# A change to a kernel

A Trainium2 kernel in Tile. Each change is traced through the code before it is run; then its result is given, and at the end why.

## The inputs

From the reference program:

~~~python
D_MODEL = 1024
BATCH = 1
SEQ = 1024
DEPTH = 1
CHUNK = 64
D_MIX = D_MODEL
CONV_WIDTH = D_MIX // 2
CONV_GROUPS = 8
CONV_K = 3
HGRN_WIDTH = D_MIX - CONV_WIDTH
HGRN_HEADS = 4
HGRN_DK = HGRN_WIDTH // HGRN_HEADS
HGRN_DV = HGRN_WIDTH // HGRN_HEADS
N_PROJ_SLOTS = 7
PROJ_WIDTH = 3 * CONV_WIDTH + 4 * HGRN_WIDTH
MEM_LEN = 256
XATTN_HEADS = 4
XATTN_HEAD_DIM = D_MODEL // XATTN_HEADS
N_GROUPS = 4
EXPERTS_PER_GROUP = 4
N_EXPERTS = N_GROUPS * EXPERTS_PER_GROUP
TOPK_IN_GROUP = 2
D_EXPERT = D_MODEL // 2
EPS = 1e-6
kernel_name = "hymba_conv_hgrn2_xattn_hiermoe_block"
_drawn_inputs = setup_inputs
def setup_inputs(seed: int = 0) -> dict:
    key = jax.random.key(seed)
    ks = jax.random.split(key, 24)
    f32 = jnp.float32
    def nrm(k, shape, scale):
        return jax.random.normal(k, shape, f32) * scale
    def gain(k, shape):
        return 1.0 + 0.02 * jax.random.normal(k, shape, f32)
    return {
        "x": jax.random.normal(ks[0], (BATCH, SEQ, D_MODEL), f32),
        "mem": jax.random.normal(ks[1], (BATCH, MEM_LEN, D_MODEL), f32),
        "mix_norm": gain(ks[2], (DEPTH, D_MODEL)),
        "w_in": nrm(ks[3], (DEPTH, D_MODEL, PROJ_WIDTH), D_MODEL ** -0.5),
        "conv_w": nrm(ks[4], (DEPTH, CONV_K, CONV_WIDTH), CONV_K ** -0.5),
        "hgrn_lb": jax.random.normal(ks[5], (DEPTH + 1, HGRN_WIDTH), f32),
        "hgrn_norm": gain(ks[6], (DEPTH, HGRN_WIDTH)),
        "w_out": nrm(ks[7], (DEPTH, D_MIX, D_MODEL), D_MIX ** -0.5),
        "xattn_norm": gain(ks[8], (DEPTH, D_MODEL)),
        "mem_norm": gain(ks[9], (DEPTH, D_MODEL)),
        "w_q": nrm(ks[10], (DEPTH, D_MODEL, D_MODEL), D_MODEL ** -0.5),
        "w_kv": nrm(ks[11], (DEPTH, D_MODEL, 2 * D_MODEL), D_MODEL ** -0.5),
        "w_o": nrm(ks[12], (DEPTH, D_MODEL, D_MODEL), D_MODEL ** -0.5),
        "ffn_norm": gain(ks[13], (DEPTH, D_MODEL)),
        "w_group": nrm(ks[14], (DEPTH, D_MODEL, N_GROUPS), D_MODEL ** -0.5),
        "b_group": nrm(ks[15], (DEPTH, N_GROUPS), 0.01),
        "w_expert": nrm(ks[16], (DEPTH, D_MODEL, N_EXPERTS), D_MODEL ** -0.5),
        "b_expert": nrm(ks[17], (DEPTH, N_EXPERTS), 0.01),
        "w_gate": nrm(ks[18], (DEPTH, N_EXPERTS, D_MODEL, D_EXPERT), D_MODEL ** -0.5),
        "w_up": nrm(ks[19], (DEPTH, N_EXPERTS, D_MODEL, D_EXPERT), D_MODEL ** -0.5),
        "w_down": nrm(ks[20], (DEPTH, N_EXPERTS, D_EXPERT, D_MODEL), D_EXPERT ** -0.5),
        "final_norm": gain(ks[21], (D_MODEL,)),
    }
def setup_inputs(seed=0):
    import zlib
    import numpy as np
    out = dict(_drawn_inputs(seed))
    spreads = {}
    factors = {'hgrn_norm': 3.512,
     'xattn_norm': 7.599,
     'mem_norm': 8.0,
     'ffn_norm': 2.733,
     'b_group': 64.0,
     'b_expert': 24.082,
     'final_norm': 7.539}
    for name, (base, spread) in spreads.items():
        noise = np.random.default_rng([zlib.crc32(name.encode()), seed]).standard_normal(out[name].shape)
        drawn = base * np.exp(spread * noise) if base else spread * noise
        out[name] = __import__('jax').numpy.asarray(drawn.astype(out[name].dtype))
    for name, factor in factors.items():
        out[name] = (out[name] * factor).astype(out[name].dtype)
    return out
~~~

## The kernel

This version passes the check below. Parts that the changes do not touch are left out, as marked.

~~~python
from collections import deque
from contextlib import ExitStack
import concourse.bass as bass
import concourse.tile as tile
from concourse import mybir
from concourse._compat import with_exitstack
F32 = mybir.dt.float32
F32R = mybir.dt.float32r
BF16 = mybir.dt.bfloat16
I32 = mybir.dt.int32
U32 = mybir.dt.uint32
U8 = mybir.dt.uint8
AF = mybir.ActivationFunctionType
ALU = mybir.AluOpType
AX = mybir.AxisListType
PE = mybir.EngineType.PE
ACT = mybir.EngineType.Activation
DVE = mybir.EngineType.DVE
PSUM = bass.MemoryType.PSUM
POOL = mybir.EngineType.Pool
DRAM = bass.MemoryType.DRAM
P = 128
T = 1024
D = 1024
NT = T // P
ND = D // P
HALF = 512
M = 256
NH = 4
NE = 16
DE = 512
EPS = 1e-6
N_SLOTS = 48
STEP = 1.5 * 2.0 ** 30
RAW = 8
ORDER = [4 * g + j for j in range(4) for g in range(4)]
LEVELS = (1, 2, 4, 8, 16, 32, 64)
ALIGNED = 16
NM = 4
V_MIX, V_XAT, V_MEM, V_FFN, V_CONV, V_LB, V_HN = 0, 8, 16, 24, 32, 44, 52
V_N = 56
C_BASE = 3 * P
C_PCOL = C_BASE + NE
C_BLANK = C_PCOL + NT
C_BIAS = C_BLANK + 1
C_NEVER = C_BIAS + 24
C_WR = C_NEVER + NT * 8
C_N = C_WR + ND * 24
MODES = "ABABABAB"
START = 12
FILL = 2
LAG = 2
class Slots:
    def __init__(self, pool, prefix, n, shape):
        self.pool, self.prefix, self.shape = pool, prefix, list(shape)
        self.free = deque(range(n))
        self.held = {}
    def get(self, dt=F32, shape=None):
        i = self.free.popleft()
        t = self.pool.tile(list(shape or self.shape), dt, tag=f"{self.prefix}{i}", bufs=1, name=f"{self.prefix}{i}")
        self.held[id(t)] = (i, t)
        return t
    def put(self, *tiles):
        for t in tiles:
            self.free.append(self.held.pop(id(t))[0])
    def left(self):
        return len(self.free)
@with_exitstack
def block_kernel(ctx: ExitStack, tc: tile.TileContext, A):
    nc = tc.nc
    act, dve, pool, pe, sp = nc.scalar, nc.vector, nc.gpsimd, nc.tensor, nc.sync
    HS = [slice(0, HALF), slice(HALF, T)]
    cut = lambda i: slice(i * P, (i + 1) * P)
    const = ctx.enter_context(tc.tile_pool(name="const", bufs=1))
    small = ctx.enter_context(tc.tile_pool(name="small", bufs=2))
    slots = Slots(ctx.enter_context(tc.tile_pool(name="slots", bufs=1)), "s", N_SLOTS, (P, T))
    banks = Slots(ctx.enter_context(tc.tile_pool(name="banks", bufs=1, space=PSUM)), "b", 8, (P, HALF))
    half = Slots(ctx.enter_context(tc.tile_pool(name="half", bufs=1)), "h", 3, (P, HALF))
    dram = ctx.enter_context(tc.tile_pool(name="dram", bufs=1, space=DRAM))
    now = [0.0]
    sides = []
    def spent(ns):
        now[0] += ns
    def side(gen, wait=0.0):
        s = [now[0] + wait, gen]
        sides.append(s)
        return s
    def step(s):
        try:
            gap = next(s[1])
            s[0] = now[0] + gap
            return True
        except StopIteration:
            sides.remove(s)
            return False
    def advance(ns):
        spent(ns)
        for s in list(sides):
            if s in sides and now[0] >= s[0]:
                step(s)
    def finish(s):
        while s in sides:
            step(s)
    ident = const.tile([P, P], F32, name="ident")
    vecs = const.tile([P, V_N], F32, name="vecs")
    ones = const.tile([P, P], F32, name="ones")
    warm = const.tile([P, 1], F32, name="warm")
    mhalf = const.tile([P, 8], F32, name="mhalf")
    tri_b = const.tile([P, P], BF16, name="tri_b")
    ones_b = const.tile([P, P], BF16, name="ones_b")
    base_b = const.tile([P, NE], BF16, name="base_b")
# ... lines 112 to 116 left out
    def busy(ps, n, after=None):
        for i in range(n):
            pe.matmul(ps[:, i % 2 * M:(i % 2 + 1) * M], ones_b if after is None else after, ones.bitcast(BF16),
                      start=True, stop=True)
    NX = T + P
    y_dram = dram.tile([8, P, T], F32, name="y_dram")
    h3d = dram.tile([NX, D], F32, name="h3d")
    acd = dram.tile([NX, D], F32, name="acd")
    def split_hi(hi, src, scale=None):
        if scale is None:
            act.copy(hi, src)
        else:
            act.activation(hi, src, AF.Copy, scale=scale)
    def split_lo(hi, lo, src, scale=None, eng=None):
        if scale is None:
            (eng or dve).tensor_tensor(lo, src, hi.bitcast(F32), op=ALU.subtract)
        else:
            dve.scalar_tensor_tensor(lo, src, scale, hi.bitcast(F32), op0=ALU.mult, op1=ALU.subtract)
    def split(hi, lo, src, scale=None):
        split_hi(hi, src, scale)
        split_lo(hi, lo, src, scale)
    def rstd_cols(out, ss, n):
        w = ss.shape[1]
        pool.tensor_scalar(out, ss, 1.0 / n, EPS, op0=ALU.mult, op1=ALU.add)
        pool.tensor_tensor(out, out, mhalf[:, 0:w], op=ALU.pow)
    class Stream:
        def __init__(self):
            self.jobs, self.flying, self.ready, self.half = deque(), deque(), {}, None
            self.limit, self.reserve, self.clock, self.depth, self.whole = 3, 0, 0.0, 2, False
            self.n, self.pooled, self.raw = 0, (), None
        def add(self, key, src, scale=None):
            self.jobs.append((key, src, scale))
        def load(self):
            while self.jobs and len(self.flying) < self.depth and (self.raw or self.raw is None and slots.left() > self.reserve):
                key, src, scale = self.jobs.popleft()
                w = slots.get() if self.raw is None else self.raw.popleft()
                sp.dma_start(w, src)
                self.clock = max(self.clock, now[0] + 2000.0) + 1500.0
                self.flying.append((key, w, scale, self.clock))
        def high(self):
            key, w, scale, _ = self.flying.popleft()
            hi, lo = slots.get(F32R), slots.get(F32R)
            split_hi(hi, w, scale)
            self.half = (key, w, scale, hi, lo)
        def low(self):
            key, w, scale, hi, lo = self.half
            self.half = None
            self.n += 1
            split_lo(hi, lo, w, scale, pool if self.n % 12 in self.pooled else dve)
            self.spare(w)
            self.ready[key] = (hi, lo)
            self.load()
        def spare(self, *ws):
            if self.raw is None:
                slots.put(*ws)
            else:
                self.raw.extend(ws)
        def run(self):
            while True:
                self.load()
                if self.half:
                    self.low()
                    yield 0.0
                elif (self.flying and (self.whole or now[0] >= self.flying[0][3]) and len(self.ready) < self.limit
                        and slots.left() >= 2 + self.reserve):
                    self.high()
                    if self.whole:
                        self.low()
                        yield 0.0
                    else:
                        yield 1200.0
                else:
                    yield 0.0
        def get(self, key):
            while key not in self.ready:
                self.load()
                if not self.half:
                    self.high()
                self.low()
            return self.ready[key]
        def drop(self, key):
            slots.put(*self.ready.pop(key))
    W = Stream()
    side(W.run())
    def products(ps, lh, ll, rh, rl, first, last):
        pe.matmul(ps, lh, rh, start=first, stop=False)
        pe.matmul(ps, lh, rl, start=False, stop=False)
        pe.matmul(ps, ll, rh, start=False, stop=last)
    def transposes(src, half):
        pt = banks.get()
        for c in range(4):
            pe.transpose(pt[:, cut(c)], src[:, cut(half * 4 + c)], ident)
        spent(440)
        return pt
    CB, CC, CX, HQ, HF, HI, HG = 0, 4, 8, 12, 16, 20, 24
    SEQ = [CC, CX, CB]
# ... lines 213 to 217 left out
    def load_x(k):
        xr = slots.get()
        for hs in HS:
            sp.dma_start(xr[:, hs], A["xT"][:, k, hs])
        xh[k], xl[k] = slots.get(F32R), slots.get(F32R)
        return xr
    def split_x(k, xr):
        for hs in HS:
            split(xh[k][:, hs], xl[k][:, hs], xr[:, hs], vecs[:, V_MIX + k:V_MIX + k + 1])
        slots.put(xr)
# ... lines 228 to 233 left out
    def load_w0(c):
        for i in SEQ[:2]:
            sp.dma_start(w0[i][0][:, c], A["w_in"][i][:, c])
    def split_w0(c):
        for i in SEQ[:2]:
            w, hi, lo = w0[i]
            split(hi[:, c], lo[:, c], w[:, c])
# ... lines 241 to 268 left out
    ssx = const.tile([P, NT], F32, name="ssx")
    rx = const.tile([P, NT], F32, name="rx")
    rbc = slots.get()
    lb = const.tile([P, 4], F32, name="lb")
    oml = const.tile([P, 4], F32, name="oml")
# ... lines 274 to 277 left out
    def begin():
        mx = small.tile([P, 4], F32, name="mx")
        e0 = small.tile([P, 4], F32, name="e0")
        e1 = small.tile([P, 4], F32, name="e1")
# ... lines 282 to 323 left out
    def proj_mm(ps, i, k, hf):
        wh, wl = W.ready[("in", i)]
        products(ps, wh[:, cut(k)], wl[:, cut(k)], xh[k][:, HS[hf]], xl[k][:, HS[hf]], k == 0, k == ND - 1)
# ... lines 327 to 350 left out
        cw = lambda tap: vecs[:, V_CONV + tap * 4 + j:V_CONV + tap * 4 + j + 1]
# ... lines 352 to 381 left out
        def gates():
            act.activation(f, z, AF.Sigmoid)
            yield 1300.0
            act.activation(k, z, AF.Sigmoid, scale=-1.0)
            slots.put(z)
            dve.tensor_scalar(f, f, oml[:, c], lb[:, c], op0=ALU.mult, op1=ALU.add)
            yield 1300.0
            dve.tensor_scalar(k, k, oml[:, c], None, op0=ALU.mult)
# ... lines 390 to 395 left out
        def silu():
            act.activation(sg, gg, AF.Sigmoid)
            yield 1300.0
            dve.tensor_tensor(gg, gg, sg, op=ALU.mult)
            slots.put(sg)
# ... lines 401 to 405 left out
    def hgrn(h, f, k, q, vt, gg):
# ... lines 407 to 430 left out
        for li, w in enumerate(LEVELS):
# ... lines 432 to 435 left out
            for c in range(NT):
# ... lines 437 to 439 left out
                else:
                    for b in range(64 // w):
                        n, p = c * 64 // w + b, 2 * b * w
                        pe.matmul(pl[p:p + w, c * w:(c + 1) * w], k4[:, n, 0, :], q4[:, n, 1, :], start=True, stop=True)
            spent(1712 if w < ALIGNED else 880)
            tv = tot[:, 0:2 * nb].rearrange("p (n two) -> p n two", two=2)
            dve.tensor_tensor(k4[:, :, 0, :], k4[:, :, 0, :], tv[:, :, 1:2].to_broadcast([P, nb, w]), op=ALU.mult)
            dve.tensor_tensor(q4[:, :, 1, :], q4[:, :, 1, :], tv[:, :, 0:1].to_broadcast([P, nb, w]), op=ALU.mult)
            nt_ = slots.get(F32, (P, HALF))
            dve.tensor_tensor(nt_[:, 0:nb], tv[:, :, 0], tv[:, :, 1], op=ALU.mult)
            if w < ALIGNED:
                dve.copy_predicated(sc.rearrange("p (n w) -> p n w", w=2 * w)[:, :, w:2 * w],
                                    masks[:, li * HALF:(li + 1) * HALF].rearrange("p (n w) -> p n w", w=w),
                                    pl.rearrange("p (n w) -> p n w", w=w))
            else:
                for p in range(0, P, 2 * w):
                    act.copy(sc[p:p + w].rearrange("p (c t) -> p c t", t=P)[:, :, p + w:p + 2 * w],
# ... lines 457 to 462 left out
        for hf in range(2):
            pt = transposes(k, hf)
            act.copy(kn[:, HS[hf]], pt)
            banks.put(pt)
            yield 1300.0
        slots.put(k)
        S = slots.get()
        for hf in range(2):
            pv = banks.get()
            for c in range(4 - hf):
                cs = cut(hf * 4 + c)
                pe.matmul(pv[:, cut(c)], kn[:, cs], vn[:, cs], start=True, stop=True)
            spent(880)
            for c in range(4 - hf):
                i = hf * 4 + c
                if i == 0:
                    dve.tensor_copy(S[:, cut(0)], pv[:, cut(0)])
                else:
                    dve.scalar_tensor_tensor(S[:, cut(i)], S[:, cut(i - 1)], tot[:, i:i + 1], pv[:, cut(c)],
                                             op0=ALU.mult, op1=ALU.add)
# ... lines 483 to 487 left out
        sso = small.tile([P, NT], F32, tag="sso", name="sso")
        ro = small.tile([P, NT], F32, tag="ro", name="ro")
        po = []
        for hf in range(2):
            po.append(banks.get())
            for c in range(4):
                i = hf * 4 + c
                pe.matmul(po[hf][:, cut(c)], sc[:, cut(i)], vn[:, cut(i)], start=True, stop=(i == 0))
                if i > 0:
                    pe.matmul(po[hf][:, cut(c)], q[:, cut(i)], S[:, cut(i - 1)], start=False, stop=True)
            spent(1750)
            for c in range(4):
# ... lines 500 to 512 left out
        for hf in range(2):
            pt = transposes(on, hf)
            dve.scalar_tensor_tensor(y[:, HS[hf]], pt, vecs[:, V_HN + h:V_HN + h + 1], gg[:, HS[hf]],
                                     op0=ALU.mult, op1=ALU.mult)
            banks.put(pt)
            yield 1300.0
        slots.put(on, gg)
# ... lines 520 to 526 left out
    for h in range(4):
        st = hgrn_inputs(h)
        if hs_ is not None:
            finish(hs_)
        hs_ = side(hgrn(h, *st))
# ... lines 532 to 544 left out
    for e in range(8):
        W.add(("o", e), A["w_o"][e])
    for s, e in enumerate(ORDER):
        for k in range(ND):
            W.add(("gu", e, k), A["w_gu"][e, k])
        if s > 0:
            for k in range(4):
                W.add(("dn", ORDER[s - 1], k), A["w_dn"][ORDER[s - 1], k])
    for k in range(4):
        W.add(("dn", ORDER[-1], k), A["w_dn"][ORDER[-1], k])
    mt = []
    def memory():
        ms = [slots.get() for _ in range(2)]
        mr = [slots.get() for _ in range(2)]
        ssm = small.tile([P, 2], F32, name="ssm")
        rm = small.tile([P, 2], F32, name="rm")
        rmb = const.tile([P, M], F32, name="rmb")
        dg = const.tile([P, M], F32, name="dg")
# ... lines 563 to 572 left out
        for i in range(2):
            dve.tensor_scalar(dg[:, cut(i)], ident, rm[:, i:i + 1], None, op0=ALU.mult)
        yield 1300.0
        pr = banks.get()
        pe.matmul(pr[:, 0:M], ones, dg, start=True, stop=True)
        spent(430)
        act.copy(rmb, pr[:, 0:M])
        banks.put(pr)
        yield 1300.0
        for i in range(2):
# ... lines 583 to 585 left out
            for k in range(4):
                ks = slice(k * M, (k + 1) * M)
                split(hi[:, ks], lo[:, ks], mr[i][:, ks], vecs[:, V_MEM + 4 * i + k:V_MEM + 4 * i + k + 1])
                yield 400.0
            slots.put(mr[i])
# ... lines 591 to 600 left out
    def kv_part(i, e, lo):
        key = (i, e // 4, lo)
        if key not in kvt:
            kvt[key] = slots.get(F32R)
        return kvt[key][:, (e % 4) * M:(e % 4 + 1) * M]
    for i in range(16):
# ... lines 607 to 610 left out
        ps = banks.get()
# ... lines 612 to 615 left out
        W.drop(("kv", i))
        split(kv_part(i // 8, i % 8, 0), kv_part(i // 8, i % 8, 1), ps[:, 0:M])
        banks.put(ps)
    for m_ in mt:
# ... lines 620 to 622 left out
    ss2 = const.tile([P, NT], F32, name="ss2")
    r2 = const.tile([P, NT], F32, name="r2")
# ... lines 625 to 627 left out
    def transposed(src, out, kill=False):
        hi, lo = slots.get(F32R), slots.get(F32R)
        out.append((hi, lo))
        for hf in range(2):
            pt = transposes(src, hf)
            if hf == 1 and kill:
                slots.put(src)
            split_hi(hi[:, HS[hf]], pt)
            yield 600.0
            split_lo(hi[:, HS[hf]], lo[:, HS[hf]], pt)
            banks.put(pt)
            yield 600.0
    xts = deque()
# ... lines 641 to 670 left out
    for h in range(NH):
        wq = [W.get(("q", h * 2 + i)) for i in range(2)]
        for d in range(ND):
# ... lines 674 to 679 left out
            hs = slice(h * M, (h + 1) * M)
            split(kh[d][:, hs], kl[d][:, hs], ps[:, 0:M], vecs[:, V_XAT + d:V_XAT + d + 1])
            banks.put(ps)
        W.drop(("q", h * 2))
# ... lines 684 to 688 left out
    def rows_times(x, wh, wl, then):
        hi, lo = x
        for n in range(2):
            ps = banks.get()
            for k in range(8):
                products(ps, hi[:, cut(k)], lo[:, cut(k)], wh[k][:, HS[n]], wl[k][:, HS[n]], k == 0, k == 7)
                advance(648)
            then(n, ps)
            banks.put(ps)
        slots.put(hi, lo)
    prob = []
    def softmax(t):
        r = r2[:, t:t + 1]
        mx = small.tile([P, 4], F32, tag="smx", name="mx")
        sm = small.tile([P, 4], F32, tag="ssm_", name="sm")
        pb = slots.get()
        prob.append(pb)
        def then(n, ps):
            m2 = mx[:, 2 * n:2 * n + 2]
            dve.tensor_reduce(m2, ps.rearrange("p (h m) -> p h m", h=2), axis=AX.X, op=ALU.max)
            dve.tensor_scalar(m2, m2, r, -1.0, op0=ALU.mult, op1=ALU.mult)
            for h in range(2 * n, 2 * n + 2):
                act.activation(pb[:, h * M:(h + 1) * M], ps[:, (h % 2) * M:(h % 2 + 1) * M], AF.Exp,
                               scale=r, bias=mx[:, h:h + 1], accum_out=sm[:, h:h + 1])
            s2 = sm[:, 2 * n:2 * n + 2]
            dve.reciprocal(s2, s2)
            for h in range(2 * n, 2 * n + 2):
                dve.tensor_scalar(pb[:, h * M:(h + 1) * M], pb[:, h * M:(h + 1) * M], sm[:, h:h + 1], None,
                                  op0=ALU.mult)
        return then
    W.limit = 1
    for t in range(NT):
        W.reserve = NT - len(prob) + 2
        x = xts.popleft()
        if t + 1 < NT:
            s = side(transposed(x1[t + 1], xts), 1500.0)
        else:
            s = side(transposed(prob[0], xts, kill=True), 1500.0)
        rows_times(x, kh, kl, softmax(t))
        finish(s)
# ... lines 729 to 732 left out
    for h in range(NH):
        W.reserve = 18 - 4 * h
        wo = [W.get(("o", h * 2 + i)) for i in range(2)]
        for mt_ in range(2):
            j = h * 2 + mt_
            vh[j], vl[j] = slots.get(F32R), slots.get(F32R)
            for n in range(2):
                ps = banks.get()
                for i in range(2):
                    e = h * 2 + i
                    products(ps, kv_part(1, e, 0)[:, cut(mt_)], kv_part(1, e, 1)[:, cut(mt_)],
                             wo[i][0][:, HS[n]], wo[i][1][:, HS[n]], i == 0, i == 1)
                    advance(648)
                split(vh[j][:, HS[n]], vl[j][:, HS[n]], ps)
                banks.put(ps)
        W.drop(("o", h * 2))
        W.drop(("o", h * 2 + 1))
    for key in list(kvt):
        slots.put(kvt.pop(key))
    fnorm = slots.get()
    pool.dma_start(fnorm, A["ffn_norm"])
    two = const.tile([P, NE], I32, name="two")
    more = const.tile([P, 1], I32, name="more")
    idf = const.tile([P, P], F32, name="idf")
    idi = const.tile([P, P], I32, name="idi")
    wts = const.tile([P, P], F32, name="wts")
    pid, pwt = banks.get(), banks.get()
    sel = []
    def route(t, x2, gap):
        tt = lambda name, shape, dt=F32: small.tile([P] + list(shape), dt, tag="rt_" + name, bufs=2, name=name)
        ss = tt("ss", [2])
        r3 = tt("r3", [1])
        h3, xT, jk = slots.get(), slots.get(), slots.get(F32, (P, HALF))
        def logits(ks):
            for k in ks:
                pe.matmul(pl[:, 0:24], xT[:, cut(k)], wr[:, k, :], start=(k == 0), stop=(k == ND - 1))
            spent(215 * len(ks))
        for n in range(2):
            pt = transposes(x2, n)
            act.copy(xT[:, HS[n]], pt)
            banks.put(pt)
            act.activation(jk, x2[:, HS[n]], AF.Square, accum_out=ss[:, n:n + 1])
            if n == 0:
# ... lines 776 to 784 left out
        if t == NT - 1:
            logits(range(4, ND))
        else:
            yield gap
            logits(range(ND))
        slots.put(xT)
        lg = tt("lg", [24])
        dve.scalar_tensor_tensor(lg, pl[:, 0:24], r3, br, op0=ALU.mult, op1=ALU.add)
        banks.put(pl)
        def largest(name, v):
            m, i = tt("m" + name, [8]), tt("i" + name, [8], U32)
            dve.max(m, v)
            dve.max_index(i, m, v)
            return m, i
        mg, ig = largest("g", lg[:, 0:8])
        ohg = tt("ohg", [4])
        ig_ = ig[:, 0:1]
        dve.tensor_tensor(ohg, iota[:, 0:4], ig_.to_broadcast([P, 4]), op=ALU.is_equal)
        act.activation(h3[:, HS[1]], x2[:, HS[1]], AF.Copy, scale=r3)
        pool.tensor_tensor(h3[:, HS[1]], h3[:, HS[1]], fnorm[:, HS[1]], op=ALU.mult)
        act.activation(h3[:, HS[0]], h3[:, HS[0]], AF.Copy, scale=r3)
        pool.dma_start(h3d[cut(t), :], h3)
        slots.put(h3)
        yield gap
        yield gap
        pk = tt("pk", [4, 4])
        dve.tensor_tensor(pk, lg[:, 8:24].rearrange("p (g j) -> p j g", j=4),
                          ohg[:, None, :].to_broadcast([P, 4, 4]), op=ALU.mult)
        el = never[:, t]
        dve.tensor_reduce(el[:, 0:4], pk, axis=AX.X, op=ALU.add)
        me, ie = largest("e", el)
        oh = tt("oh", [2, 4])
        dve.tensor_tensor(oh, iota[:, None, 0:4].to_broadcast([P, 2, 4]),
                          ie[:, 0:2, None].to_broadcast([P, 2, 4]), op=ALU.is_equal)
        O = const.tile([P, 2, 4, 4], BF16, name=f"sel{t}")
# ... lines 820 to 823 left out
        pk_ = banks.get()
        pe.matmul(pk_[:, 0:NE], ones_b, base_b, start=True, stop=False)
        for u in range(t):
            for j in range(2):
                pe.matmul(pk_[:, 0:NE], ones_b, sel[u][:, j], start=False, stop=False)
        for j in range(2):
            pe.matmul(pk_[:, 0:NE], tri_b, sel[t][:, j], start=False, stop=(j == 1))
        spent(60 * t)
        rk = tt("rk", [2, NE])
        dve.tensor_tensor(rk, sel[t], pk_[:, None, 0:NE].to_broadcast([P, 2, NE]), op=ALU.mult)
        banks.put(pk_)
        rr, up, lo, row = (tt(n, [2]) for n in ("rr", "up", "lo", "row"))
        dve.tensor_reduce(rr, rk, axis=AX.X, op=ALU.add)
        dve.tensor_scalar(up, rr, 0.5 - P / 2, STEP, op0=ALU.add, op1=ALU.add)
        dve.scalar_tensor_tensor(lo, up, STEP, rr, op0=ALU.subtract, op1=ALU.subtract)
        dve.tensor_scalar(up, up, STEP, None, op0=ALU.subtract)
        dve.tensor_scalar(row, lo, pcol[:, t:t + 1], None, op0=ALU.add)
        yield gap
        ov = slots.get(F32R, (P, 2, 4, P))
        for j in range(2):
            dve.tensor_scalar(ov[:, j, 0], iota, lo[:, j:j + 1], 0.0, op0=ALU.add, op1=ALU.is_equal)
            dve.tensor_scalar(ov[:, j, 1], steps, up[:, j:j + 1], row[:, j:j + 1], op0=ALU.is_equal, op1=ALU.mult)
        yield gap
        for j in range(2):
            pe.matmul(pid[:, 0:P], ov[:, j, 0], ov[:, j, 1], start=(t == 0 and j == 0),
                      stop=(t == NT - 1 and j == 1))
        spent(220)
        if t == NT - 1:
            dve.tensor_scalar(idi, pid[:, 0:P], blank, None, op0=ALU.add)
            pc = banks.get()
            for u in range(NT):
                for j in range(2):
                    pe.matmul(pc[:, 0:NE], ones_b, sel[u][:, j], start=(u + j == 0), stop=(u + j == NT))
            cf = tt("cf", [NE])
            mc = tt("mc", [1])
            dve.tensor_reduce(mc, pc[:, 0:NE], axis=AX.X, op=ALU.max)
            dve.tensor_scalar(more, mc, float(2 * P), None, op0=ALU.is_gt)
            dve.tensor_scalar(cf, pc[:, 0:NE], float(P), None, op0=ALU.is_gt)
            dve.tensor_copy(two, cf)
            banks.put(pc)
            dve.tensor_scalar(idf, pid[:, 0:P], blank, None, op0=ALU.add)
        yield gap
        pool.dma_start(acd[cut(t), :], x2)
        slots.put(x2)
        ng, n1, sg, x2_, dn = (tt(n, [1]) for n in ("ng", "n1", "sg", "x2", "dn"))
        eg = tt("eg", [4])
        w2, wh, wl = tt("w2", [2]), tt("wh", [2], F32R), tt("wl", [2], F32R)
        dve.tensor_scalar(ng, mg[:, 0:1], -1.0, None, op0=ALU.mult)
        dve.tensor_scalar(n1, me[:, 0:1], -1.0, None, op0=ALU.mult)
        act.activation(eg, lg[:, 0:4], AF.Exp, bias=ng, accum_out=sg)
        act.activation(x2_, me[:, 1:2], AF.Exp, bias=n1)
        dve.tensor_scalar(dn, x2_, 1.0, sg, op0=ALU.add, op1=ALU.mult)
        dve.reciprocal(w2[:, 0:1], dn)
        dve.tensor_tensor(w2[:, 1:2], w2[:, 0:1], x2_, op=ALU.mult)
        split(wh, wl, w2)
        yield gap
        for j in range(2):
            for a, w in enumerate((wh, wl)):
                dve.tensor_scalar(ov[:, j, 2 + a], steps, up[:, j:j + 1], w[:, j:j + 1].bitcast(F32),
                                  op0=ALU.is_equal, op1=ALU.mult)
        yield gap
        for j in range(2):
            pe.matmul(pwt[:, 0:2 * P], ov[:, j, 0], ov[:, j, 2:4], start=(t == 0 and j == 0),
                      stop=(t == NT - 1 and j == 1))
        slots.put(ov)
# ... lines 889 to 893 left out
    for t in range(NT):
        x = xts.popleft()
        s = side(transposed(prob[t + 1], xts, kill=True), 1500.0) if t + 1 < NT else None
        def then(n, ps, t=t):
            dve.tensor_tensor(x1[t][:, HS[n]], ps, x1[t][:, HS[n]], op=ALU.add)
            if t == NT - 1 and n == 0:
                rl.append(route(t, x1[t], 0.0))
                next(rl[0])
        rows_times(x, vh, vl, then)
        if s is not None:
            finish(s)
        if t + 1 < NT:
            rs.append(side(route(t, x1[t], 1500.0), 1300.0))
        if len(rs) > 2 or t == NT - 2:
            finish(rs.popleft())
    for r in rs:
        finish(r)
    slots.put(*vh, *vl)
    stop_w, W.limit = W.limit, 0
    finish(side(rl[0]))
    banks.put(pid, pwt)
    slots.put(fnorm, cst)
    W.limit, W.reserve, W.depth = 0, 0, 4
    def slot(e, i):
        return idi[:, e * 8 + i:e * 8 + i + 1], wts[:, e * 8 + i:e * 8 + i + 1]
    xg = [slots.get() for _ in range(2)]
    og = [slots.get() for _ in range(2)]
    x0_bufs = deque([slots.get(F32R) for _ in range(2)] for _ in range(2))
    x1_buf = [slots.get(F32R) for _ in range(2)]
    hid = [slots.get(F32R) for _ in range(2)]
    gu_banks = [banks.get() for _ in range(4)]
    dn_banks = [banks.get() for _ in range(2)]
    for t in xg:
        pool.memset(t, 0.0)
    def gather(ix, i):
        rows = bass.IndirectOffsetOnAxis(ap=ix, axis=0)
        pool.indirect_dma_start(out=xg[i], out_offset=None, in_=h3d, in_offset=rows,
                                bounds_check=T - 1, oob_is_err=False)
    def turned(i, x):
        ops = []
        for h in range(2):
            pt = banks.get()
            for c in range(4):
                pe.transpose(pt[:, cut(c)], xg[i][:, cut(4 * h + c)], ident)
            ops += [lambda h=h, pt=pt: split_hi(x[0][:, HS[h]], pt),
                    lambda h=h, pt=pt: split_lo(x[0][:, HS[h]], x[1][:, HS[h]], pt)]
            banks.put(pt)
        return ops
    def gate_up(i, x, w, k):
        xh, xl = (x_[:, cut(k)] for x_ in x)
        wh, wl = w
        for lh, r, first, last in ((xh, wh, k == 0, False), (xh, wl, False, False), (xl, wh, False, k == ND - 1)):
            for n in range(2):
                pe.matmul(gu_banks[2 * i + n], lh, r[:, HS[n]], start=first, stop=last)
    def hidden(i):
        act.activation(hrow[i], gu_banks[2 * i], AF.Silu)
        dve.tensor_tensor(hrow[i], hrow[i], gu_banks[2 * i + 1], op=ALU.mult)
    def over(i):
        pt = banks.get()
        for c in range(4):
            pe.transpose(pt[:, cut(c)], hrow[i][:, cut(c)], ident)
        split_hi(hid[i][:, HS[0]], pt)
        split_lo(hid[i][:, HS[0]], hid[i][:, HS[1]], pt)
        banks.put(pt)
    def down(i, w, k):
        hh, hl = hid[i][:, cut(k)], hid[i][:, cut(4 + k)]
        wh, wl = w
        for lh, r, first, last in ((hh, wh, k == 0, False), (hh, wl, False, False), (hl, wh, False, k == 3)):
            for n in range(2):
                pe.matmul(dn_banks[n], lh, r[:, HS[n]], start=first, stop=last)
    def weighted(i, wcol):
        for n in range(2):
            act.activation(og[i][:, HS[n]], dn_banks[n], AF.Copy, scale=wcol)
    def add_rows(i, ix):
        rows = bass.IndirectOffsetOnAxis(ap=ix, axis=0)
        pool.indirect_dma_start(out=acd, in_=og[i], in_offset=None, compute_op=ALU.add, out_offset=rows)
    def run(ops):
        for f in ops:
            f()
    def second(e, work, ps):
        with tc.If(flags[e] > 0, preferred_fallthrough_block=True):
            work()
    hrow = [half.get() for _ in range(2)]
    routed = half.get(BF16, (P, P))
    act.copy(routed, idf)
    act.activation(warm, routed[:, 0:1], AF.Silu)
    for b in gu_banks:
        busy(b, 2 * FILL, routed)
    half.put(routed)
    def others():
        vm = nc.values_load(more[0:1, 0:1], min_val=0, max_val=1)
        with tc.If(vm > 0):
            with tc.For_i(0, NE, 1) as e:
                def weights(name, k):
                    hi, lo = slots.get(F32R), slots.get(F32R)
                    w = slots.get()
                    sp.dma_start(w, A[name][bass.ds(e, 1), k].rearrange("o p f -> (o p) f"))
                    split(hi, lo, w)
                    slots.put(w, hi, lo)
                    return hi, lo
                with tc.For_i(2, NT, 2) as t:
                    ix, wc = [], []
                    xs = [x0_bufs[0], x1_buf]
                    for i in range(2):
                        ix.append(small.tile([P, 1], I32, tag=f"ix{i}", name="ix"))
                        wc.append(small.tile([P, 1], F32, tag=f"wc{i}", name="wc"))
                        dve.tensor_copy(ix[i], idi[:, bass.ds(e * 8 + t + i, 1)])
                        dve.tensor_copy(wc[i], wts[:, bass.ds(e * 8 + t + i, 1)])
                        gather(ix[i], i)
                        run(turned(i, xs[i]))
                    for k in range(ND):
                        w = weights("w_gu", k)
                        for i in range(2):
                            gate_up(i, xs[i], w, k)
                    for i in range(2):
                        hidden(i)
                        over(i)
                    for i in range(2):
                        for k in range(4):
                            down(i, weights("w_dn", k), k)
                        weighted(i, wc[i])
                        add_rows(i, ix[i])
    def fetch(e, i):
        gather(slot(e, i)[0], i)
    for i in range(2):
        fetch(ORDER[0], i)
    others()
    for i in range(2):
        fetch(ORDER[0], i)
    class Weights:
        def __init__(self, jobs, flying, ready, n_raw):
            self.jobs, self.ready = jobs, ready
            self.flying = deque((key, w) for key, w, _, _ in flying)
            self.raw = deque()
            self.want = n_raw - len(self.flying)
            self.pair = deque()
            while self.want:
                self.raw.append(slots.free.popleft())
                self.want -= 1
            while slots.free:
                self.pair.append(slots.free.popleft())
        def place(self, free, dt):
            i = free.popleft()
            t = slots.pool.tile(list(slots.shape), dt, tag=f"s{i}", bufs=1, name=f"s{i}")
            slots.held[id(t)] = (i, t)
            return t
        def put(self, free, *tiles):
            for t in tiles:
                free.append(slots.held.pop(id(t))[0])
        def load(self):
            while self.jobs and self.raw:
                key, src, _ = self.jobs.popleft()
                w = self.place(self.raw, F32)
                sp.dma_start(w, src)
                self.flying.append((key, w))
        def split(self, n):
            while n > 0 and self.flying and len(self.pair) >= 2:
                key, w = self.flying.popleft()
                hi, lo = self.place(self.pair, F32R), self.place(self.pair, F32R)
                split(hi, lo, w)
                self.put(self.raw, w)
                self.ready[key] = (hi, lo)
                self.load()
                n -= 1
        def get(self, key):
            while key not in self.ready:
                assert self.flying and len(self.pair) >= 2, key
                self.split(1)
            return self.ready[key]
        def drop(self, key):
            self.put(self.pair, *self.ready.pop(key))
    with tc.manual_schedule():
        flags = [pe.value_load(two[0:1, e:e + 1], min_val=0, max_val=1) for e in range(NE)]
        X = Weights(W.jobs, W.flying, W.ready, RAW)
        X.load()
        x0 = x0_bufs[0]
        for i, x in enumerate((x0, x1_buf)):
            run(turned(i, x))
        for i in range(2):
            fetch(ORDER[1], i)
        for s, e in enumerate(ORDER):
            p = ORDER[s - 1] if s else None
            nx = ORDER[s + 1] if s + 1 < NE else None
            for k in range(ND):
                gate_up(0, x0, X.get(("gu", e, k)), k)
                X.split(1)
            hidden(0)
            ws = [X.get(("gu", e, k)) for k in range(ND)]
            def more_rows():
                for k in range(ND):
                    gate_up(1, x1_buf, ws[k], k)
            second(e, more_rows, gu_banks[2])
            for k in range(ND):
                X.drop(("gu", e, k))
            if nx is not None:
                x0 = x0_bufs[(s + 1) % 2]
                ops = turned(0, x0)
                if s + 2 < NE:
                    fetch(ORDER[s + 2], 0)
                run(ops)
            X.split(2)
            hidden(1)
            if p is not None:
                wd = [X.get(("dn", p, k)) for k in range(4)]
                for k in range(4):
                    down(0, wd[k], k)
                X.split(1)
                weighted(0, slot(p, 0)[1])
                add_rows(0, slot(p, 0)[0])
            if nx is not None:
                ops = turned(1, x1_buf)
                if s + 2 < NE:
                    fetch(ORDER[s + 2], 1)
                run(ops)
            over(0)
            X.split(2)
            if p is not None:
                def more_down():
                    for k in range(4):
                        down(1, wd[k], k)
                second(p, more_down, dn_banks[0])
                weighted(1, slot(p, 1)[1])
                add_rows(1, slot(p, 1)[0])
                for k in range(4):
                    X.drop(("dn", p, k))
            over(1)
        LAST = ORDER[-1]
        wd = [X.get(("dn", LAST, k)) for k in range(4)]
        def more_down():
            for k in range(4):
                down(1, wd[k], k)
        second(LAST, more_down, dn_banks[0])
        weighted(1, slot(LAST, 1)[1])
        add_rows(1, slot(LAST, 1)[0])
        for k in range(4):
            down(0, wd[k], k)
    for k in range(4):
        X.drop(("dn", LAST, k))
    slots.free.extend((*X.raw, *X.pair))
    slots.put(*xg, og[0], *x0_bufs[0], *x0_bufs[1], *x1_buf, *hid)
    banks.put(*gu_banks)
    acc = [slots.get() for _ in range(NT)]
    for t in range(NT):
        sp.dma_start(acc[t], acd[cut(t), :])
    row, fn, oh = slots.get(), slots.get(), slots.get(F32R)
    pool.iota(row, pattern=[[1, T]], base=0, channel_multiplier=0, allow_small_or_imprecise_dtypes=True)
    pool.dma_start(fn, A["final_norm"])
    dve.tensor_scalar(oh, row, idf[:, LAST * 8:LAST * 8 + 1], None, op0=ALU.is_equal)
    og = slots.get(F32R), slots.get(F32R)
    for n in range(2):
        split(og[0][:, HS[n]], og[1][:, HS[n]], dn_banks[n], slot(LAST, 0)[1])
    banks.put(*dn_banks)
    ssf = const.tile([P, 2 * NT], F32, name="ssf")
    rf = const.tile([P, NT], F32, name="rf")
    pss, jk = {}, {}
    def placed(t):
        jk[t] = slots.get()
        pss[t] = [banks.get() for _ in range(2)]
        for n, ps in enumerate(pss[t]):
            for i in range(2):
                pe.matmul(ps, oh[:, cut(t)], og[i][:, HS[n]], start=(i == 0), stop=(i == 1 and MODES[t] != "B"))
            if MODES[t] == "B":
                pe.matmul(ps, ident, acc[t][:, HS[n]], start=False, stop=True)
    def added(t):
        if MODES[t] != "B":
            for n, ps in enumerate(pss[t]):
                dve.tensor_tensor(acc[t][:, HS[n]], ps, acc[t][:, HS[n]], op=ALU.add)
    def summed(t):
        r, s2 = rf[:, t:t + 1], [ssf[:, 2 * t + n:2 * t + n + 1] for n in range(2)]
        if MODES[t] == "B":
            for n, ps in enumerate(pss[t]):
                act.activation(jk[t][:, HS[n]], ps, AF.Square, scale=1.0 / 32.0, accum_out=s2[n])
            pool.tensor_scalar(r, s2[0], s2[1], EPS, op0=ALU.add, op1=ALU.add)
        else:
            act.activation(jk[t], acc[t], AF.Square, scale=1.0 / 32.0, accum_out=s2[0])
            pool.tensor_scalar(r, s2[0], EPS, None, op0=ALU.add)
        pool.tensor_tensor(r, r, mhalf[:, 0:1], op=ALU.pow)
        slots.put(jk[t])
    def scaled(t):
        r = rf[:, t:t + 1]
        if MODES[t] == "A":
            dve.scalar_tensor_tensor(acc[t], acc[t], r, fn, op0=ALU.mult, op1=ALU.mult)
        elif MODES[t] == "B":
            for n, ps in enumerate(pss[t]):
                dve.scalar_tensor_tensor(acc[t][:, HS[n]], ps, r, fn[:, HS[n]], op0=ALU.mult, op1=ALU.mult)
        else:
            act.activation(acc[t], acc[t], AF.Copy, scale=r)
            pool.tensor_tensor(acc[t], acc[t], fn, op=ALU.mult)
        banks.put(*pss[t])
        sp.dma_start(A["out"][cut(t), :], acc[t])
    with tc.manual_schedule():
        for t in range(NT + LAG):
            if t < NT:
# ... lines 1187 to 1191 left out
def layout(inputs):
    import numpy as np
    I = {k: np.asarray(v) for k, v in inputs.items()}
# ... lines 1195 to 1197 left out
    A = {"x": c(x), "xT": c(x.T.reshape(ND, P, T).transpose(1, 0, 2))}
    cols = lambda v: np.asarray(v).reshape(-1, P).T
    A["vecs"] = c(np.concatenate([
        cols(I["mix_norm"][0]), cols(I["xattn_norm"][0]), cols(I["mem_norm"][0]), cols(I["ffn_norm"][0]),
        cols(I["conv_w"][0].reshape(-1)), cols(I["hgrn_lb"].reshape(-1)), cols(I["hgrn_norm"][0])], axis=1))
    A["w_in"] = c(I["w_in"][0].reshape(ND, P, 28, P).transpose(2, 1, 0, 3).reshape(28, P, T))
    A["mem"] = c(I["mem"][0])
# ... lines 1205 to 1208 left out
    A["w_o"] = c(I["w_o"][0].reshape(8, P, D))
    gu = [I[n][0].reshape(NE, ND, P, DE) for n in ("w_gate", "w_up")]
    A["w_gu"] = c(np.concatenate(gu, axis=3))
    A["ffn_norm"] = c(np.broadcast_to(I["ffn_norm"][0][None], (P, D)))
    A["w_dn"] = c(I["w_down"][0].reshape(NE, 4, P, D))
    A["final_norm"] = c(np.broadcast_to(I["final_norm"][None], (P, D)))
    rows = lambda v: np.broadcast_to(np.asarray(v, f), (P, len(v)))
    first = np.zeros((P, NE), f)
    first[0] = np.arange(NE) * T
    wr = np.concatenate([I["w_group"][0], np.zeros((D, 4), f), I["w_expert"][0]], axis=1)
    never = f(-3.0e38)
    A["cst"] = c(np.concatenate([
        np.triu(np.ones((P, P), f), 1), rows(np.arange(P)), rows(np.arange(P) * P), first,
        np.arange(P, dtype=f)[:, None] + np.arange(NT, dtype=f) * P - T,
        np.arange(T, T + P, dtype=f)[:, None],
        rows(np.concatenate([I["b_group"][0], np.full(4, never), I["b_expert"][0]])),
        np.full((P, NT * 8), never), wr.reshape(ND, P, 24).transpose(1, 0, 2).reshape(P, ND * 24)], axis=1))
    A["ident"] = np.eye(P, dtype=f)
    mk = np.zeros((P, NM, 64), f)
    for li, w in enumerate(LEVELS[:NM]):
        for j in range(64):
            b0 = (j // w) * 2 * w
# ... lines 1231 to 1233 left out
def kernel(**inputs):
# ... lines 1235 to 1239 left out
    A = {}
    feed = {}
    for name, a in arrays.items():
        feed[f"in_{name}_dram"] = a
        A[name] = nc.dram_tensor(f"in_{name}_dram", a.shape, mybir.dt.from_np(a.dtype), kind="ExternalInput").ap()
    A["out"] = nc.dram_tensor("out_0_dram", (T, D), F32, kind="ExternalOutput").ap()
    with tile.TileContext(nc) as tc:
        block_kernel(tc, A)
    r = run_bass_kernel_spmd(nc, [feed], core_ids=[0])
    return np.asarray(r.results[0]["out_0_dram"]).reshape(1, T, D)
~~~

## The check

Each version is built for the chip and then run in the instruction-level simulator with its race detector on. The run must end, and the outputs must be finite and agree with the reference within bounds. A version can fail by a data race, a semaphore race, a deadlock, NaN or inf, wrong values, a read of memory that it has not written, or a refusal by the build. The simulator fills memory that was never written with NaN and refuses most reads of bytes that still belong to an earlier tile. Tile gives a tile its slot at its first write; tiles of one tag take their slots in the order in which the code first writes them, while other ready work may be reordered; a deadlock over slots is found when the kernel is built. The race detector takes semaphore waits and drains, with what follows from them, as order. Queue order serves between TensorE's matmuls and transposes, except in the row-tile case below; on another engine it does not order a compute instruction's write after an earlier compute instruction's read, whatever the distance. It also counts as data races, when nothing orders them, two engines on one PSUM bank and 32-partition quadrant, reads included; two matmuls from different row tiles of one tiling mode into one bank and quadrant; and two Pool instructions in which different Q7 cores both read or both write the same 16 partitions, the cores being counted from each operand's start partition. A wait on an engine's compute instruction covers its earlier compute instructions. Most reads of SBUF or PSUM bytes last written under another tensor's name are refused, padding included.

## Change 1, to the kernel above

~~~diff
--- before.py
+++ after.py
@@ -751,7 +751,10 @@
         slots.put(kvt.pop(key))
     fnorm = slots.get()
     pool.dma_start(fnorm, A["ffn_norm"])
-    two = const.tile([P, NE], I32, name="two")
+    two = const.tile([P, 1], I32, name="two")
+    bits = const.tile([P, NE], F32, name="bits")
+    for e in range(NE):
+        pool.memset(bits[:, e:e + 1], 2.0 ** e)
     more = const.tile([P, 1], I32, name="more")
     idf = const.tile([P, P], F32, name="idf")
     idi = const.tile([P, P], I32, name="idi")
@@ -855,11 +858,13 @@
                 for j in range(2):
                     pe.matmul(pc[:, 0:NE], ones_b, sel[u][:, j], start=(u + j == 0), stop=(u + j == NT))
             cf = tt("cf", [NE])
+            cw = tt("cw", [1])
             mc = tt("mc", [1])
             dve.tensor_reduce(mc, pc[:, 0:NE], axis=AX.X, op=ALU.max)
             dve.tensor_scalar(more, mc, float(2 * P), None, op0=ALU.is_gt)
-            dve.tensor_scalar(cf, pc[:, 0:NE], float(P), None, op0=ALU.is_gt)
-            dve.tensor_copy(two, cf)
+            dve.scalar_tensor_tensor(cf, pc[:, 0:NE], float(P), bits, op0=ALU.is_gt, op1=ALU.mult)
+            dve.tensor_reduce(cw, cf, axis=AX.X, op=ALU.add)
+            dve.tensor_copy(two, cw)
             banks.put(pc)
             dve.tensor_scalar(idf, pid[:, 0:P], blank, None, op0=ALU.add)
         yield gap
@@ -923,21 +928,26 @@
     hid = [slots.get(F32R) for _ in range(2)]
     gu_banks = [banks.get() for _ in range(4)]
     dn_banks = [banks.get() for _ in range(2)]
+    turn_banks = [banks.get() for _ in range(2)]
+    out_banks = dn_banks, gu_banks[2:4]
     for t in xg:
         pool.memset(t, 0.0)
     def gather(ix, i):
         rows = bass.IndirectOffsetOnAxis(ap=ix, axis=0)
         pool.indirect_dma_start(out=xg[i], out_offset=None, in_=h3d, in_offset=rows,
                                 bounds_check=T - 1, oob_is_err=False)
-    def turned(i, x):
+    def turned(i, x, e=None):
+        pts = turn_banks
+        def turn(cs):
+            for h, pt in enumerate(pts):
+                for c in cs:
+                    pe.transpose(pt[:, cut(c)], xg[i][:, cut(4 * h + c)], ident)
+        turn(range(0, 1))
+        second(e if i else None, lambda: turn(range(1, 4)))
         ops = []
-        for h in range(2):
-            pt = banks.get()
-            for c in range(4):
-                pe.transpose(pt[:, cut(c)], xg[i][:, cut(4 * h + c)], ident)
+        for h, pt in enumerate(pts):
             ops += [lambda h=h, pt=pt: split_hi(x[0][:, HS[h]], pt),
                     lambda h=h, pt=pt: split_lo(x[0][:, HS[h]], x[1][:, HS[h]], pt)]
-            banks.put(pt)
         return ops
     def gate_up(i, x, w, k):
         xh, xl = (x_[:, cut(k)] for x_ in x)
@@ -948,31 +958,39 @@
     def hidden(i):
         act.activation(hrow[i], gu_banks[2 * i], AF.Silu)
         dve.tensor_tensor(hrow[i], hrow[i], gu_banks[2 * i + 1], op=ALU.mult)
-    def over(i):
-        pt = banks.get()
-        for c in range(4):
-            pe.transpose(pt[:, cut(c)], hrow[i][:, cut(c)], ident)
+    def over(i, e=None):
+        pt = turn_banks[i]
+        def turn(cs):
+            for c in cs:
+                pe.transpose(pt[:, cut(c)], hrow[i][:, cut(c)], ident)
+        turn(range(0, 1))
+        second(e if i else None, lambda: turn(range(1, 4)))
         split_hi(hid[i][:, HS[0]], pt)
         split_lo(hid[i][:, HS[0]], hid[i][:, HS[1]], pt)
-        banks.put(pt)
     def down(i, w, k):
         hh, hl = hid[i][:, cut(k)], hid[i][:, cut(4 + k)]
         wh, wl = w
         for lh, r, first, last in ((hh, wh, k == 0, False), (hh, wl, False, False), (hl, wh, False, k == 3)):
             for n in range(2):
-                pe.matmul(dn_banks[n], lh, r[:, HS[n]], start=first, stop=last)
+                pe.matmul(out_banks[i][n], lh, r[:, HS[n]], start=first, stop=last)
     def weighted(i, wcol):
-        for n in range(2):
-            act.activation(og[i][:, HS[n]], dn_banks[n], AF.Copy, scale=wcol)
+        act.activation(og[i][:, HS[0]], out_banks[i][0], AF.Copy, scale=wcol)
+        if i:
+            dve.tensor_scalar(og[i][:, HS[1]], out_banks[i][1], wcol, None, op0=ALU.mult)
+        else:
+            act.activation(og[i][:, HS[1]], out_banks[i][1], AF.Copy, scale=wcol)
     def add_rows(i, ix):
         rows = bass.IndirectOffsetOnAxis(ap=ix, axis=0)
         pool.indirect_dma_start(out=acd, in_=og[i], in_offset=None, compute_op=ALU.add, out_offset=rows)
     def run(ops):
         for f in ops:
             f()
-    def second(e, work, ps):
-        with tc.If(flags[e] > 0, preferred_fallthrough_block=True):
+    def second(e, work):
+        if e is None:
             work()
+        if e is not None:
+            with tc.If((flags & (1 << e)) > 0, preferred_fallthrough_block=True):
+                work()
     hrow = [half.get() for _ in range(2)]
     routed = half.get(BF16, (P, P))
     act.copy(routed, idf)
@@ -1063,12 +1081,12 @@
         def drop(self, key):
             self.put(self.pair, *self.ready.pop(key))
     with tc.manual_schedule():
-        flags = [pe.value_load(two[0:1, e:e + 1], min_val=0, max_val=1) for e in range(NE)]
+        flags = pe.value_load(two[0:1, 0:1], min_val=0, max_val=(1 << NE) - 1)
         X = Weights(W.jobs, W.flying, W.ready, RAW)
         X.load()
         x0 = x0_bufs[0]
         for i, x in enumerate((x0, x1_buf)):
-            run(turned(i, x))
+            run(turned(i, x, ORDER[0]))
         for i in range(2):
             fetch(ORDER[1], i)
         for s, e in enumerate(ORDER):
@@ -1082,7 +1100,7 @@
             def more_rows():
                 for k in range(ND):
                     gate_up(1, x1_buf, ws[k], k)
-            second(e, more_rows, gu_banks[2])
+            second(e, more_rows)
             for k in range(ND):
                 X.drop(("gu", e, k))
             if nx is not None:
@@ -1100,29 +1118,30 @@
                 X.split(1)
                 weighted(0, slot(p, 0)[1])
                 add_rows(0, slot(p, 0)[0])
-            if nx is not None:
-                ops = turned(1, x1_buf)
-                if s + 2 < NE:
-                    fetch(ORDER[s + 2], 1)
-                run(ops)
             over(0)
-            X.split(2)
+            X.split(1)
             if p is not None:
                 def more_down():
                     for k in range(4):
                         down(1, wd[k], k)
-                second(p, more_down, dn_banks[0])
+                second(p, more_down)
                 weighted(1, slot(p, 1)[1])
                 add_rows(1, slot(p, 1)[0])
                 for k in range(4):
                     X.drop(("dn", p, k))
-            over(1)
+            over(1, e)
+            X.split(1)
+            if nx is not None:
+                ops = turned(1, x1_buf, nx)
+                if s + 2 < NE:
+                    fetch(ORDER[s + 2], 1)
+                run(ops)
         LAST = ORDER[-1]
         wd = [X.get(("dn", LAST, k)) for k in range(4)]
         def more_down():
             for k in range(4):
                 down(1, wd[k], k)
-        second(LAST, more_down, dn_banks[0])
+        second(LAST, more_down)
         weighted(1, slot(LAST, 1)[1])
         add_rows(1, slot(LAST, 1)[0])
         for k in range(4):
@@ -1142,7 +1161,7 @@
     og = slots.get(F32R), slots.get(F32R)
     for n in range(2):
         split(og[0][:, HS[n]], og[1][:, HS[n]], dn_banks[n], slot(LAST, 0)[1])
-    banks.put(*dn_banks)
+    banks.put(*dn_banks, *turn_banks)
     ssf = const.tile([P, 2 * NT], F32, name="ssf")
     rf = const.tile([P, NT], F32, name="rf")
     pss, jk = {}, {}
~~~

### Trace

1. The hunks, in order.
- a. `two` becomes [P,1] I32; new const `bits` [P,16] F32, written by 16 Pool memsets.
- b. `route`, t=7: `cf = (pc>128)*bits`, new `cw` (tag `rt_cw`) is its sum, `two` copies `cw`.
- c. `turn_banks` holds two banks for the whole expert phase; `out_banks = dn_banks, gu_banks[2:4]`; `turned` transposes c=0 always and c=1..3 through `second`.
- d. `over(i,e)` uses `turn_banks[i]` likewise; `down` and `weighted` use `out_banks[i]`; half 1 of `weighted(1)` moves to DVE; `second` tests a bit of `flags`.
- e. One `value_load`; the prologue passes `ORDER[0]`.
- f. `second` loses `ps`.
- g. Loop order: `over(0)`, split 1, `more_down`, `weighted(1)`, `over(1,e)`, split 1, `turned(1,x1_buf,nx)`.
- h. `turn_banks` are put back with `dn_banks`.

2. Is the bit word exact and legal? `bits` holds 1, 2, ..., 32768. The largest sum is 65535, below 2^24, so the fp32 reduce and the copy to I32 are exact, and `max_val=(1 << 16) - 1` covers it. The `scalar_tensor_tensor` has one PSUM input (`pc`) and one SBUF input (`bits`). The memsets write SBUF, all from partition 0 and in distinct columns, so each Q7 core keeps its own 16 partitions. All 16 columns are traced before `route` reads them. Bit e matches column e of `pc`, the index the old `two[0:1, e:e+1]` used. Whether a loaded value accepts `&` is decided in the builder; the Trainium skill does not say.

3. Do the banks suffice? After `banks.put(pid, pwt)` eight are free; 4 + 2 + 2 = 8 are taken. `turned` and `over` no longer call `banks.get()`, `busy` receives `gu_banks`, and the printed `others` takes none. At the tail `banks.put(*gu_banks)` and hunk h return all eight before `placed` takes two per tile. The deque never runs dry.

4. Can a skipped block leave unwritten PSUM under a full read? `split_hi` reads all 512 columns of `pt`, while a skipped `second` leaves only columns 0:128 fresh. The prologue runs `turned(0, x0, ORDER[0])` first: `e if i else None` gives None, `work()` runs, and both `turn_banks` are written in columns 0:512 under their own names. The banks are not given back until the tail, so later partial writes sit on owned, finite bytes. `gu_banks[2]` and `[3]` are filled by `busy(b, 4, routed)`: `i % 2 * M` covers 0:256 and 256:512. No unwritten byte is read.

5. Does stale data reach a result? Expert e, flag set: at trip s-1 `turned(1, x1_buf, nx)` with nx = e transposes all eight chunks; at trip s `more_rows` runs, `hidden(1)` fills `hrow[1]`, `over(1,e)` transposes all four chunks; at trip s+1 `second(p, more_down)` with p = e runs. All four test the same bit. Trip 0 gets `x1_buf` from the prologue with `ORDER[0]`; trip 15 has nx None, and the tail runs `second(LAST, more_down)`. Flag clear: `x1_buf` and `hid[1]` hold mixed data, but their readers `gate_up(1)` and `down(1)` are skipped. `weighted(1)` then scales stale `gu_banks[2:4]` and `add_rows(1)` uses `idi` column e*8+1. With at most 128 tokens `pid` is empty there, so the index is `blank`, rows 1024 to 1151 of `acd`; the tail reads `acd[cut(t)]` for t up to 7 only. The write of `wts` lies in lines left out.

6. Can the stale values grow to inf? `busy` sums 128 indices of about 1100, near 1.4e5; `hidden(1)` squares that to about 2e10. A second squaring needs that value back in `gu_banks[2:4]`, through `down(1)`, which runs only when `hid[1]` came from a real `gate_up(1)`. Without that loop everything stays finite.

7. Does `down(1)` destroy gate values still needed? At trip s: `more_rows` writes banks `gu[2]`, `gu[3]`; `hidden(1)` reads them into `hrow[1]`; later `more_down` writes them with `first = k == 0`; `weighted(1)` reads; trip s+1 `gate_up(1)` restarts with `k == 0`. Each group opens with start, one group per bank at a time. `over(1,e)` reads only `hrow[1]`. In `others` both `hidden(i)` precede both `down(i)`, and `e` is None, so `flags` is never touched before it exists. The trace order is right in both places.

8. Two engines on one bank when a block is skipped? `gu[2]`: ACT in `hidden(1)` (Silu), ACT in `weighted(1)` half 0. `gu[3]`: DVE in `hidden(1)`, DVE in `weighted(1)` half 1. With `more_down` or `more_rows` skipped, consecutive accesses of each bank are reads by one engine, so no wait inside the skipped block is relied on. The DVE operand set is one PSUM tensor, an SBUF pointer `wcol` and an SBUF F32 output. Its write of `og[1][:, 512:1024]` follows the earlier `add_rows(1)` read; in the expert loop both are traced outside any If, and Tile tracks the pair.

9. The same question for `turn_banks`. The chain per trip is `turned(0)` on both banks, `over(0)` on bank 0, `over(1)` on bank 1, `turned(1)` on both. Each begins with the unconditional `turn(range(0, 1))`, which touches every bank it uses and reads `xg[i]` or `hrow[i]`. The waits on the previous ACT and DVE readers, on the gather and on `hidden` are therefore met outside the If. `split_lo` reads `hi`, so DVE follows ACT on the bank. What remains is the wait of `split_hi` and of `fetch(ORDER[s+2], 1)` on TensorE work that ends in a skippable block; Tile generates it from the tracked accesses, and the printed lines bypass no tracking.

10. Removed waits. `down(1)` no longer waits for `weighted(0)`, and `down(0)` no longer for `weighted(1)`; they use different banks now. The tail `split` reads `dn_banks`, which `down(0)` of LAST wrote through `out_banks[0]`.

11. Does `X.get` hit its assert? 48 slots less 12 held and 8 raw leave 28, or 14 pairs. Trip 0: 14 after the k loop, 6 after the drop, then +2, +1, +1 = 10. Trip 1: 14, 6, then +2, +1, +1 = 10, drop 4, +1 = 7 (gu chunks 0 to 6 of the next expert). Trip 2: chunk 7, four dn and two gu fill 14, and the pattern of trip 1 repeats. At trip 15 only the four dn jobs remain and are split early. Every key is ready or has a free pair.

12. Weighing. No fault certain on every schedule was found. Possible ones, in the order met: a build refusal of `flags & (1 << e)`, then a missing order around the new conditional transposes. The riskiest new access is the full-bank read of `turn_banks` after a skipped block; `turn(range(0, 1))` outside the If and the unconditional prologue `turned(0, ...)` close it. The version is expected to pass.

Verdict before the run: it passes the check (chance of passing: 72 in 100).

### Result

The version passed the check. It also gave the right result on a Trainium2 chip.

## Why change 1 passed

A near version read memory that it had not written, or went out of bounds:

~~~text
RuntimeError: Attempt to read data for psum tensor b6_7528 (id: 336) accessed memory that's potentially conflicting with
  - b6_7499 (line 60, id: 334)
~~~

From that version to this one:

~~~diff
--- before.py
+++ after.py
@@ -929,4 +929,5 @@
     gu_banks = [banks.get() for _ in range(4)]
     dn_banks = [banks.get() for _ in range(2)]
+    turn_banks = [banks.get() for _ in range(2)]
     out_banks = dn_banks, gu_banks[2:4]
     for t in xg:
@@ -937,5 +938,5 @@
                                 bounds_check=T - 1, oob_is_err=False)
     def turned(i, x, e=None):
-        pts = [banks.get() for _ in range(2)]
+        pts = turn_banks
         def turn(cs):
             for h, pt in enumerate(pts):
@@ -948,5 +949,4 @@
             ops += [lambda h=h, pt=pt: split_hi(x[0][:, HS[h]], pt),
                     lambda h=h, pt=pt: split_lo(x[0][:, HS[h]], x[1][:, HS[h]], pt)]
-        banks.put(*pts)
         return ops
     def gate_up(i, x, w, k):
@@ -960,5 +960,5 @@
         dve.tensor_tensor(hrow[i], hrow[i], gu_banks[2 * i + 1], op=ALU.mult)
     def over(i, e=None):
-        pt = banks.get()
+        pt = turn_banks[i]
         def turn(cs):
             for c in cs:
@@ -968,5 +968,4 @@
         split_hi(hid[i][:, HS[0]], pt)
         split_lo(hid[i][:, HS[0]], hid[i][:, HS[1]], pt)
-        banks.put(pt)
     def down(i, w, k):
         hh, hl = hid[i][:, cut(k)], hid[i][:, cut(4 + k)]
@@ -1163,5 +1162,5 @@
     for n in range(2):
         split(og[0][:, HS[n]], og[1][:, HS[n]], dn_banks[n], slot(LAST, 0)[1])
-    banks.put(*dn_banks)
+    banks.put(*dn_banks, *turn_banks)
     ssf = const.tile([P, 2 * NT], F32, name="ssf")
     rf = const.tile([P, NT], F32, name="rf")
~~~

The riskiest place is the full-width read of a transpose bank after a skipped block. `turn(range(0, 1))` writes columns 0:128 always, columns 128:512 are written only inside `second`, and `split_hi` reads all 512 columns of `pt` outside the If.

The deciding rule comes from the check and the message: most reads of bytes last written under another tensor's name are refused, as this one was. The near version took `pts` and `pt` from `banks.get()` on each call, so every call put new tiles on the two banks left free by `gu_banks` and `dn_banks`. With an expert's bit clear, nothing wrote columns 128:512 under the new name, and they were still those of the earlier tile: `b6_7528` was read over bytes of `b6_7499`, both on tag `b6`. The message does not say whether `turned(1, ...)` or `over(1, e)` made the read.

The line that keeps this version right is `turn_banks = [banks.get() for _ in range(2)]`, held until `banks.put(*dn_banks, *turn_banks)`. The banks keep one name, and a `turned` with `e if i else None` giving None fills all 512 columns of both before any skippable one. Stale columns then feed only skipped matmuls or rows 1024 to 1151 of `acd`.

The original kernel also used `banks.get()` per call, but there all four transposes were unconditional. The near version on a chip: not run; the stale data would likely have been discarded.

The trace in hindsight. The forecast was right, and step 4 decided it: `turn_banks` are fully written under their own names by an unconditional `turned` and not returned until the tail, which is what the near version lacked. No step that the verdict rests on is found false. Step 11 miscounts its last trip: by its own pattern seven gu chunks are ready when trip 15 starts, so one gu chunk and eight dn chunks, not four, are still to be split; there are pairs for them all the same. The result settles the doubt of step 2 (`flags & (1 << e)` builds) and that of step 9 (waits on TensorE work ending in a skippable block hold on this run). Steps 3 and 11 rested on left-out lines having returned every bank and slot, and the 14 of trip 0 in step 11 also on at least six chunks being in `W.ready` beforehand, which the printed lines do not show (from none, the k loop ends at 9, and `X.get` still finds its pairs); step 5 on the unprinted write of `wts`; step 6 on estimated magnitudes; the close of step 9 on Tile's tracking rather than a printed line.

To carry over. When part of a tile's writes moves inside a `tc.If` while its reader stays outside and reads the whole tile, check that the tile keeps one name across calls and that an unconditional write has covered every byte under that name first.
